# A change to a kernel

A Trainium2 kernel in Tile for eight cores. Each change is traced through the code before it is run; then its result is given, and at the end why.

## The inputs

From the reference program:

~~~python
D_MODEL = 2048
BATCH = 1
SEQ = 512
DEPTH = 1
CHUNK = 64
CONV_WIDTH = D_MODEL
CONV_K = 3
SSM_WIDTH = D_MODEL // 2
SSM_GROUP = 16
SSM_GROUPS = SSM_WIDTH // SSM_GROUP
SSM_STATE = 64
DT_MIN = 0.001
DT_MAX = 0.1
RMS_EPS = 1e-6
_SIZES = (CONV_WIDTH, CONV_WIDTH, CONV_WIDTH, CONV_WIDTH,
          SSM_WIDTH, SSM_WIDTH,
          D_MODEL, D_MODEL)
N_IN = int(sum(_SIZES))
SPLITS = tuple(int(s) for s in np.cumsum(_SIZES)[:-1])
D_MIX = D_MODEL
WIDTH_A = D_MIX // 2
WIDTH_B = D_MIX - WIDTH_A
CHUNK_2 = 128
HEADS_A = 8
DH_A = WIDTH_A // HEADS_A
HEADS_B = 16
DH_B = WIDTH_B // HEADS_B
Q_BLOCK = 128
EPS = 1e-6
SPLIT_SIZES = (WIDTH_A, WIDTH_A, WIDTH_A, WIDTH_B, WIDTH_B, WIDTH_B, WIDTH_B, HEADS_B)
D_IN = sum(SPLIT_SIZES)
_drawn_inputs = setup_float32
def setup_float32(seed=0):
    out = dict(first_inputs(seed))
    for name, value in second_inputs(seed + 1).items():
        if name != "x":
            out[name + "_2"] = value
    return out
def setup_float32(seed=0):
    import zlib
    import numpy as np
    out = dict(_drawn_inputs(seed))
    spreads = {}
    factors = {'norm_g': 5.152,
     'a_re': 64.0,
     'a_im': 64.0,
     'log_dt': 64.0,
     'b_re': 64.0,
     'b_im': 64.0,
     'c_re': 64.0,
     'c_im': 64.0,
     'b_glu': 200.0,
     'b_ada_2': 4.881,
     'ln_v_b_2': 8.0,
     'd_skip': 3.435,
     'w_glu': 4.84,
     'w_out_b': 2.993}
    for name, (base, spread) in spreads.items():
        noise = np.random.default_rng([zlib.crc32(name.encode()), seed]).standard_normal(out[name].shape)
        drawn = base * np.exp(spread * noise) if base else spread * noise
        out[name] = __import__('jax').numpy.asarray(drawn.astype(out[name].dtype))
    for name, factor in factors.items():
        out[name] = (out[name] * factor).astype(out[name].dtype)
    return out
def setup_inputs():
    return {k: jnp.asarray(v).astype(jnp.bfloat16) for k, v in setup_float32(0).items()}
~~~

## The kernel

This version passes the check below. Parts that the changes do not touch are left out, as marked.

~~~python
import math
import numpy as np
import concourse.bass as bass
from concourse import mybir
_AX = ("core_a", "core_b", "hbm")
def input_shard_spec():
    col3 = (None, None, _AX)
    grp = (None, _AX, None)
    return {
        "x": col3, "norm_g": (None, _AX),
        "conv_w": col3, "w_out_a": col3, "w_glu": col3, "w_out_b": col3, "w_o": col3, "w_out_2": col3,
        "a_re": grp, "a_im": grp, "log_dt": (None, _AX),
        "b_re": (None, _AX, None, None), "b_im": (None, _AX, None, None),
        "c_re": (None, _AX, None, None), "c_im": (None, _AX, None, None),
        "d_skip": grp, "b_glu": (None, _AX), "final_g": (_AX,),
        "norm_g_2": (None, _AX), "ln_v_g_2": (None, _AX), "ln_v_b_2": (None, _AX),
        "w_s_2": (None, _AX, None, None), "b_s_2": (None, _AX, None), "b_f_2": (None, _AX),
        "final_g_2": (_AX,),
    }
def kernel(tc, ins, outs):
    nc = tc.nc
    BF, F32 = mybir.dt.bfloat16, mybir.dt.float32
    A = mybir.AluOpType
    ACT = mybir.ActivationFunctionType
    X = mybir.AxisListType.X
    V, S, G, T, SY = nc.vector, nc.scalar, nc.gpsimd, nc.tensor, nc.sync
    out = outs[0]
    GRP = [list(range(8))]
    D, EPS, TWO_PI = 2048, 1e-6, 6.283184
    MAGIC = 12582912.0
# ... lines 31 to 46 left out
    with es:
# ... lines 48 to 53 left out
        ET = mybir.EngineType
        es.enter_context(tc.manual_schedule(engines={ET.PE, ET.DVE, ET.Activation, ET.SP, ET.Pool}))
        def acc(shape, dt=F32):
            return pacc.tile(shape, dt, name="acc", tag="acc")
        def aux(shape, dt=F32):
            return paux.tile(shape, dt, name="aux", tag="aux")
        def sb(shape, dt, name, tag=None, bufs=None):
            kw = {}
            if bufs:
                kw["bufs"] = bufs
            return ap_.tile(shape, dt, name=name, tag=tag or name, **kw)
        def table(name):
            S.preload_act_table_set(name)
        xs = sb([128, 4, 256], BF, "xs", tag="xq")
        SY.dma_start(out=xs[:], in_=ins["x"][0].rearrange("(k p) n -> p k n", p=128))
        cb = cp.tile([128, 448], BF, name="cb")
        S.dma_start(out=cb[:, 0:192], in_=cb_d[:, 0:192])
        gcb = cp.tile([128, 2], BF, name="gcb")
        S.dma_start(out=gcb[:], in_=ins["norm_g"][0].rearrange("(b p) -> p b", p=128))
        pid = SY.partition_id()
        def slab(i):
            return wp.tile([128, 16, 258 if i == 5 else 256], BF, name="w", tag="w%d" % i)
        def wcol(src, off, n):
            return src[0, :, bass.ds(pid * n + off, n)].rearrange("(k p) n -> p k n", p=128)
        def wfull(src):
            return src[0].rearrange("(k p) n -> p k n", p=128)
# ... lines 80 to 84 left out
        prow2 = cp.tile([8, 128], BF, name="prow2")
        SY.dma_start(out=prow2[0:4, :], in_=ins["a_re"][0].rearrange("(q a) p -> q (a p)", a=2))
        SY.dma_start(out=prow2[4:8, :], in_=ins["a_im"][0].rearrange("(q a) p -> q (a p)", a=2))
        ldt = cp.tile([4, 2], BF, name="ldt")
        SY.dma_start(out=ldt[:], in_=ins["log_dt"][0].rearrange("(q a) -> q a", a=2))
        prow = cp.tile([64, 128], BF, name="prow")
# ... lines 91 to 98 left out
        cf = cp.tile([128, 580], F32, name="cf")
        epst = cp.tile([128, 2], F32, name="epst")
        uf, blk16, glm, gpm = cf[:, 0:128], cf[:, 128:256], cf[:, 256:384], cf[:, 384:388]
        identf, iota = cf[:, 388:516], cf[:, 516:580]
        epsc = epst[:, 0:1]
# ... lines 104 to 107 left out
        table("natural_log_exp_and_others")
        p_wz = acc([128, 512])
        def warm(n):
            for _ in range(n):
                T.matmul(p_wz[:], lhsT=wz[:, 0:128], rhs=wz[:], start=True, stop=True)
        warm(5)
        ssq = sb([128, 4], F32, "ssq")
        xsj = sb([128, 256], BF, "xsj", tag="bt")
        for k in range(4):
            S.activation(xsj[:], xs[:, k], ACT.Square, accum_out=ssq[:, k:k + 1])
        gcol = cp.tile([128, 2], F32, name="gcol")
# ... lines 119 to 121 left out
        hT = gp_.tile([128, 8, 2, 512], BF, name="hT", tag="gA")
        sxg = gp_.tile([128, 8, 4], F32, name="sxg")
        shg = gp_.tile([128, 8, 2], F32, name="shg")
        ybg = gp_.tile([128, 8, 512], BF, name="ybg")
        yag = gp_.tile([128, 8, 2, 512], BF, name="yag", tag="gB")
        yb2g = gp_.tile([128, 8, 512], BF, name="yb2g")
        def bc(cc, i, dst, src, pat):
            cc.remote_dma_broadcast_einops(dst, src, remote_sem=cc.sems[i], repeat=pat)
            cc.wait_inc(cc.sems[i], 16, acquire=[dst])
        _ctx = es.enter_context(contextlib.ExitStack())
        cc = _ctx.enter_context(tc.collective(replica_groups=GRP, shared_outs=[hT[:], sxg[:], shg[:], ybg[:], yag[:], yb2g[:]], sems=10))
        for c in range(2):
            p_x = aux([128, 4, 128], BF)
            for k in range(4):
                T.transpose(p_x[:, k], xs[:, k, 128 * c:128 * c + 128], identb)
            for hh in range(2):
                o = slice(256 * hh, 256 * hh + 256)
                V.tensor_scalar(hown[:, c, o], p_x[:, 2 * hh:2 * hh + 2].rearrange("p k t -> p (k t)"), gcol[:, c:c + 1], None, A.mult)
                bc(cc, 2 * c + hh, hT[:, :, c, o], hown[:, c, o], "R p t -> S p R t")
# ... lines 141 to 148 left out
        bre = cp.tile([128, 4, 16], BF, name="bre")
        bim = cp.tile([128, 4, 16], BF, name="bim")
        SY.dma_start(out=bre[:], in_=ins["b_re"][0].rearrange("g p c -> (g p) c").rearrange("(q r) c -> r q c", r=128))
        SY.dma_start(out=bim[:], in_=ins["b_im"][0].rearrange("g p c -> (g p) c").rearrange("(q r) c -> r q c", r=128))
        SY.dma_start(out=prow[26:32, :], in_=ins["conv_w"][0].rearrange("k (b p) -> (k b) p", p=128))
        SY.dma_start(out=prow[32:33, :], in_=ins["d_skip"][0].rearrange("g c -> (g c)").unsqueeze(0))
        SY.dma_start(out=prow[33:34, :], in_=ins["b_glu"][:, :])
        SY.dma_start(out=prow[0:16, :], in_=ins["c_2"][0].rearrange("(r p) -> r p", p=128))
        def gated_slab(i):
            t = slab(i)
            V.tensor_copy(t[0:1, 0, 0:1], hown[0:1, 1, 511:512])
            return t
# ... lines 161 to 171 left out
        cfb = cp.tile([128, 388], BF, name="cfb")
        SY.dma_start(out=cfb[:], in_=cf_d[:, :])
        cld = cp.tile([128, 2, 2, 64], BF, name="cld")
        for ri, nm in ((0, "c_re"), (1, "c_im")):
            for cpy in range(2):
                SY.dma_start(out=cld[:, ri, cpy, :], in_=ins[nm][0].rearrange("g c p -> (g c) p"))
        SY.dma_start(out=w_uz[:, :, 128:256], in_=wcol(ins["w_in"], 9216, 128))
        w_bg = gated_slab(3)
        SY.dma_start(out=w_bg[:, :, 0:256], in_=wcol(ins["w_in"], 2048, 256))
        w_ad = []
        def load_ad(s):
            t = slab(0) if s == 2 else gated_slab((4, 6)[s])
            SY.dma_start(out=t[:, :, 0:256], in_=wcol(ins["w_ada_2"], 2048 * s, 256))
            w_ad.append(t)
# ... lines 186 to 194 left out
        bad_bc = cp.tile([128, 256], BF, name="bad_bc")
        SY.dma_start(out=bad_bc[:], in_=ins["b_ada_2"][0, bass.ds(pid * 256 + 4096, 256)].unsqueeze(0).partition_broadcast(128))
        fg_bc = cp.tile([128, 256], BF, name="fg_bc")
        SY.dma_start(out=fg_bc[:], in_=ins["final_g"][:].unsqueeze(0).partition_broadcast(128))
        fg2_bc = cp.tile([128, 256], BF, name="fg2_bc")
        SY.dma_start(out=fg2_bc[:], in_=ins["final_g_2"][:].unsqueeze(0).partition_broadcast(128))
        lnb_bc = cp.tile([128, 128], BF, name="lnb_bc")
        SY.dma_start(out=lnb_bc[:], in_=ins["ln_v_b_2"][:, :].partition_broadcast(128))
        bf_bc = cp.tile([128, 2], BF, name="bf_bc")
        SY.dma_start(out=bf_bc[:], in_=ins["b_f_2"][:, :].partition_broadcast(128))
        wsl = cp.tile([128, 128], BF, name="wsl")
        SY.dma_start(out=wsl[:], in_=ins["w_s_2"][0, 0])
        bsr = cp.tile([1, 128], BF, name="bsr")
# ... lines 208 to 224 left out
        def load_late(src, which):
# ... lines 226 to 233 left out
            elif which == "g2":
                late["g2"] = slab(3)
                V.tensor_copy(late["g2"][0:1, 0, 0:1], src)
                for q in range(2):
                    SY.dma_start(out=late["g2"][:, 8 * q:8 * q + 8, 0:128], in_=wcol(ins["w_in_2"], 6144, 128)[:, 8 * q:8 * q + 8])
            else:
                late["w2"] = slab(4)
                V.tensor_copy(late["w2"][0:1, 0, 0:1], src)
                for q in range(2):
                    SY.dma_start(out=late["w2"][:, 8 * q:8 * q + 8, 0:256], in_=wfull(ins["w_out_2"])[:, 8 * q:8 * q + 8])
        def proj(w, coff):
            ps = acc([128, 512])
            for kt in range(16):
                T.matmul(ps[:], lhsT=w[:, kt, coff:coff + 128], rhs=hT[:, kt // 2, kt % 2, :], start=(kt == 0), stop=(kt == 15))
            return ps
        ps_v = [acc([128, 512]) for _ in range(2)]
        def v_piece(c, hh):
            o = slice(256 * hh, 256 * hh + 256)
            for b in range(2):
                for r in range(8):
                    T.matmul(ps_v[b][:, o], lhsT=w_v[:, 2 * r + c, 128 * b:128 * b + 128], rhs=hT[:, r, c, o],
                             start=(r + c + hh == 0), stop=(r + c == 8), skip_group_check=True)
        v_piece(0, 0)
        p_pt = aux([128, 8], BF)
        T.transpose(p_pt[:], prow2[:], identb[0:8, 0:8])
        V.tensor_copy(cf[:, 388:516], identb)
        V.tensor_copy(cf[:, 516:580], cb[:, 128:192])
        ldrow = cp.tile([4, 2, 64], BF, name="ldrow")
        V.tensor_copy(ldrow[:], ldt[:].unsqueeze(2).to_broadcast([4, 2, 64]))
        pc = cp.tile([128, 8], F32, name="pc")
        V.tensor_copy(pc[:], p_pt[:])
        p_ld = aux([128, 4], BF)
        T.transpose(p_ld[:], ldrow[:].rearrange("g a p -> g (a p)"), identb[0:4, 0:4])
        v_piece(0, 1)
# ... lines 268 to 271 left out
        V.tensor_reduce(sx[:], sxg[:].rearrange("p r k -> p k r"), X, A.add)
        S.activation(sx[:], sx[:], ACT.Ln, scale=1.0 / D, bias=epsc)
        S.activation(sx[:], sx[:], ACT.Exp, scale=-0.5)
        xr = sb([128, 4], F32, "xr")
        V.tensor_tensor(xr[:], ar, dtt[:], A.mult)
        fr1 = sb([128, 4], F32, "fr1")
        V.scalar_tensor_tensor(fr1[:], ai, 1.0 / (2.0 * math.pi), dtt[:], A.mult, A.mult)
        xm = sb([128, 9, 4], F32, "xm")
        V.tensor_tensor(xm[:], iota[:, 0:9].unsqueeze(2).to_broadcast([128, 9, 4]),
                        xr[:].unsqueeze(1).to_broadcast([128, 9, 4]), A.mult)
        mag = sb([128, 9, 4], F32, "mag")
        S.activation(mag[:], xm[:], ACT.Exp)
        table("silu_and_others")
        th = sb([128, 4], F32, "th")
        S.activation(th[:], xr[:], ACT.Tanh, scale=0.5)
        sxs = sb([128, 2, 4], BF, "sxs")
        mg_t = sb([128, 2, 296], F32, "mg_t", tag="t4b")
        s4 = sb([128, 4], F32, "s4")
        def turns(ap, scr):
            V.tensor_scalar(scr, ap, MAGIC, MAGIC, A.add, A.subtract)
            yield
            V.tensor_tensor(ap, ap, scr, A.subtract)
        def weave(*gens):
            gens = list(gens)
            while gens:
                for g in list(gens):
                    try:
                        next(g)
                    except StopIteration:
                        gens.remove(g)
# ... lines 302 to 306 left out
        def angles():
# ... lines 308 to 310 left out
            yield
            V.tensor_tensor(ang[:, 0, 0:36].rearrange("p (t g) -> p t g", g=4), iota[:, 0:9].unsqueeze(2).to_broadcast([128, 9, 4]),
                            fr1[:].unsqueeze(1).to_broadcast([128, 9, 4]), A.mult)
            V.tensor_scalar(ang[:, 0, 292:296], fr1[:], 0.5, None, A.mult)
            yield from turns(fr8[:], s4[:])
            yield
            V.tensor_tensor(ang[:, 0, 36:292].rearrange("p (g n) -> p g n", g=4), iota.unsqueeze(1).to_broadcast([128, 4, 64]),
                            fr8[:].unsqueeze(2).to_broadcast([128, 4, 64]), A.mult)
            yield
            V.tensor_scalar(ang[:, 1, :], ang[:, 0, :], 0.25, None, A.add)
            yield
            yield from turns(ang[:], mg_t[:])
        def split2(dst, src):
            V.tensor_copy(dst[:, 0], src)
            V.tensor_tensor(dst[:, 1], src, dst[:, 0], A.subtract)
        def bcast_rows(ps, hl, n):
            for k in range(n):
                for w in range(2):
                    T.matmul(ps[:, 128 * k:128 * k + 128], lhsT=hl[:, w, k:k + 1].to_broadcast([128, 128]), rhs=identb,
                             start=(k + w == 0), stop=(w == 1), skip_group_check=True)
        def scales():
            V.tensor_copy(sxs[:, 0], sx[:])
            yield
            V.tensor_tensor(sxs[:, 1], sx[:], sxs[:, 0], A.subtract)
            yield
# ... lines 336 to 350 left out
        v_piece(1, 0)
        p_rx = aux([128, 512])
        bcast_rows(p_rx, sxs, 4)
        rx = sb([128, 512], F32, "rx")
        S.copy(rx[:], p_rx[:])
        rx2 = sb([128, 512], F32, "rx2", tag="hown")
        S.activation(rx2[:], p_rx[:], ACT.Square)
        trg = sb([128, 2, 296], F32, "trg")
        S.activation(trg[:], ang[:], ACT.Sin, scale=TWO_PI)
        v_piece(1, 1)
        rho = sb([128, 4, 2, 64], F32, "rho")
        G.tensor_copy(rho[:].rearrange("p g r n -> p g (r n)"), mag[:, 8, :].unsqueeze(2).to_broadcast([128, 4, 128]))
        G.memset(rho[:, :, :, 0:1], 0.0)
        er = sb([128, 9, 4], F32, "er")
        ei = sb([128, 9, 4], F32, "ei")
        V.tensor_tensor(er[:], mag[:], trg[:, 1, 0:36].rearrange("p (t g) -> p t g", g=4), A.mult)
        V.tensor_tensor(ei[:], mag[:], trg[:, 0, 0:36].rearrange("p (t g) -> p t g", g=4), A.mult)
        lr = sb([128, 4], F32, "lr")
        cm1 = sb([128, 4], F32, "cm1")
        V.tensor_tensor(lr[:], em1[:], trg[:, 1, 4:8], A.mult)
        V.scalar_tensor_tensor(cm1[:], trg[:, 0, 292:296], -2.0, trg[:, 0, 292:296], A.mult, A.mult)
        V.tensor_tensor(lr[:], lr[:], cm1[:], A.add)
        li = ei[:, 1, :]
        qr = sb([128, 4], F32, "qr")
        qi = sb([128, 4], F32, "qi")
        V.tensor_tensor(qi[:], li, ar, A.mult)
        V.tensor_tensor(s4b[:], li, ai, A.mult)
        V.tensor_tensor(qr[:], lr[:], ar, A.mult)
        V.tensor_tensor(s4[:], lr[:], ai, A.mult)
        V.tensor_tensor(qr[:], qr[:], s4b[:], A.add)
        V.tensor_tensor(qi[:], qi[:], s4[:], A.subtract)
        V.tensor_tensor(qr[:], qr[:], den[:], A.mult)
        V.tensor_tensor(qi[:], qi[:], den[:], A.mult)
        b4 = lambda t: t.unsqueeze(2).to_broadcast([128, 4, 16])
        brr = sb([128, 4, 16], F32, "brr")
        bri = sb([128, 4, 16], F32, "bri")
        s64 = sb([128, 2, 4, 16], F32, "s64")
        V.tensor_tensor(bri[:], b4(qr[:]), bim[:], A.mult)
        V.tensor_tensor(s64[:, 0], b4(qi[:]), bre[:], A.mult)
        V.tensor_tensor(brr[:], b4(qr[:]), bre[:], A.mult)
        V.tensor_tensor(s64[:, 1], b4(qi[:]), bim[:], A.mult)
        V.tensor_tensor(bri[:], bri[:], s64[:, 0], A.add)
        V.tensor_tensor(brr[:], brr[:], s64[:, 1], A.subtract)
        e8 = lambda t: t[:, 0:8, :].unsqueeze(3).to_broadcast([128, 8, 4, 16])
        b8 = lambda t: t[:].unsqueeze(1).to_broadcast([128, 8, 4, 16])
        ba1 = sb([128, 8, 4, 16], F32, "ba1", tag="t4a")
        ba2 = sb([128, 8, 4, 16], F32, "ba2", tag="t4b")
        bap = sb([128, 2, 8, 4, 16], F32, "bap", tag="um")
        G.tensor_tensor(bap[:, 0], e8(er), b8(bri), A.mult)
        G.tensor_tensor(bap[:, 1], e8(ei), b8(brr), A.mult)
        G.tensor_tensor(bap[:, 0], bap[:, 0], bap[:, 1], A.add)
        V.tensor_tensor(ba1[:], e8(er), b8(brr), A.mult)
        V.tensor_tensor(ba2[:], e8(ei), b8(bri), A.mult)
        V.tensor_tensor(ba1[:], ba1[:], ba2[:], A.subtract)
        vs = sb([128, 2, 512], BF, "vs")
        for b in range(2):
            V.tensor_tensor(vs[:, b], ps_v[b][:], rx2[:], A.mult)
        for ri, src in ((0, ba1[:]), (1, bap[:, 0])):
            for a in range(2):
                sl = slice(64 * a, 64 * a + 64)
                S.copy(baz[sl, :, ri, :, a, :], src[sl])
        bazf = baz[:].rearrange("p t r g a c -> p t r (g a c)")
        sinn = trg[:, 0, 36:292].rearrange("p (g n) -> p g n", g=4)
        cosn = trg[:, 1, 36:292].rearrange("p (g n) -> p g n", g=4)
        cn = sb([128, 2, 512], BF, "cn")
        ya = sb([128, 2, 512], BF, "ya")
        V.tensor_copy(cf[:, 0:388], cfb[:])
        for b in range(2):
            ps = proj(w_cg, 128 * b)
            V.tensor_tensor(cv[:, b, 2:514], ps[:], vs[:, b], A.mult)
        p_pt2 = aux([128, 64], BF)
        T.transpose(p_pt2[:], prow[:], identb[0:64, 0:64])
        qc = cp.tile([128, 34], F32, name="qc")
        S.copy(qc[:], p_pt2[:, 0:34])
        cwh = sb([128, 6], F32, "cwh")
        V.tensor_scalar(cwh[:], qc[:, 26:32], 0.5, None, A.mult)
        bgh = sb([128, 1], F32, "bgh")
        V.tensor_scalar(bgh[:], qc[:, 33:34], 0.5, None, A.mult)
        cwc = lambda k, b: cwh[:, 2 * k + b:2 * k + b + 1]
        for b in range(2):
            S.activation(cn[:, b], cv[:, b, 0:512], ACT.Copy, scale=cwc(0, b))
        cnd = sb([128, 16], F32, "cnd")
        S.activation(cnd[:], qc[:, 0:16], ACT.Tanh, scale=0.5)
        def conv(b):
            V.scalar_tensor_tensor(cn[:, b], cv[:, b, 1:513], cwc(1, b), cn[:, b], A.mult, A.add)
            V.scalar_tensor_tensor(cn[:, b], cv[:, b, 2:514], cwc(2, b), cn[:, b], A.mult, A.add)
            G.tensor_tensor(cn[:, b], cn[:, b], rx[:], A.mult)
        conv(0)
        conv(1)
        cndb = sb([128, 16], BF, "cndb")
        V.tensor_scalar(cnd[:], cnd[:], 0.5, 0.5, A.mult, A.add)
        um = sb([128, 4, 512], BF, "um")
        ut = sb([128, 64, 8], BF, "ut")
        utf = ut[:].rearrange("p n j -> p (n j)")
        ps_u = proj(w_uz, 0)
        V.tensor_tensor(utf, ps_u[:], rx[:], A.mult)
        V.tensor_tensor(cndb[:], cnd[:], qc[:, 0:16], A.mult)
        for g in range(4):
            if g % 2:
                S.activation(um[:, g], utf, ACT.Copy, scale=gpm[:, g:g + 1])
            else:
                V.tensor_scalar(um[:, g], utf, gpm[:, g:g + 1], None, A.mult)
        bt = sb([128, 2, 8, 128], BF, "bt")
        for ri in range(2):
            p_bt = aux([128, 8, 128], BF)
            for t in range(8):
                T.transpose(p_bt[:, t], bazf[:, t, ri], identb)
            if ri == 0:
                V.tensor_copy(bt[:, ri], p_bt[:])
            else:
                S.copy(bt[:, ri], p_bt[:])
        ctb = sb([128, 2, 128], BF, "ctb")
        p_ct = aux([128, 2, 128], BF)
        for ri in range(2):
            T.transpose(p_ct[:, ri], cld[:, ri].rearrange("p a b -> p (a b)"), identb)
        V.tensor_copy(ctb[:, 0], p_ct[:, 0])
        V.tensor_scalar(ctb[:, 1], p_ct[:, 1], -1.0, None, A.mult)
        ps_z = proj(w_uz, 128)
        zth = sb([128, 512], BF, "zth", tag="sgz", bufs=2)
        zr = sb([128, 512], F32, "zr", tag="zr0")
        V.tensor_tensor(zr[:], ps_z[:], rx[:], A.mult)
        S.activation(zth[:], zr[:], ACT.Tanh, scale=0.5)
        zbs = sb([128, 512], BF, "zbs")
        umv = um[:].rearrange("p g (n j) -> p g n j", j=8)
        p_v = aux([128, 4, 2, 64])
        for g in range(4):
            for ri in range(2):
                for j in range(8):
                    T.matmul(p_v[:, g, ri], lhsT=bt[:, ri, 7 - j], rhs=umv[:, g, :, j], start=(j == 0), stop=(j == 7))
        ctm = sb([128, 2, 128], F32, "ctm")
        G.tensor_tensor(ctm[:], ctb[:], glm.unsqueeze(1).to_broadcast([128, 2, 128]), A.mult)
        cow = sb([128, 2, 4, 16], F32, "cow")
        ctv = ctm[:].rearrange("p r (g a c) -> p r g a c", g=4, a=2)
        G.tensor_tensor(cow[:], ctv[:, :, :, 0], ctv[:, :, :, 1], A.add)
        cmx = sb([128, 4, 2, 8, 2, 16], BF, "cmx")
        co = lambda ri: cow[:, ri].unsqueeze(2).to_broadcast([128, 4, 8, 16])
        e9 = lambda t: t[:, 1:9, :].rearrange("p j g -> p g j").unsqueeze(3).to_broadcast([128, 4, 8, 16])
        c1s = []
        for ri, (i1, i2, op) in enumerate(((0, 1, A.add), (1, 0, A.subtract))):
            c1 = sb([128, 4, 8, 16], F32, "c1", tag=("t4a", "t4b")[ri])
            c2 = sb([128, 4, 8, 16], F32, "c2", tag="zr1")
            G.tensor_tensor(c1[:], co(i1), e9(er), A.mult)
            G.tensor_tensor(c2[:], co(i2), e9(ei), A.mult)
            G.tensor_tensor(c1[:], c1[:], c2[:], op)
            c1s.append(c1)
        sv = sb([128, 4, 2, 64], F32, "sv")
        s2 = sb([128, 4, 2, 64], F32, "s2", tag="hown")
        V.tensor_tensor(sv[:], p_v[:], cosn.unsqueeze(2).to_broadcast([128, 4, 2, 64]), A.mult)
        V.tensor_tensor(s2[:, :, 0], p_v[:, :, 1], sinn, A.mult)
        V.tensor_tensor(s2[:, :, 1], p_v[:, :, 0], sinn, A.mult)
        V.tensor_tensor(sv[:, :, 0], sv[:, :, 0], s2[:, :, 0], A.add)
        V.tensor_tensor(sv[:, :, 1], sv[:, :, 1], s2[:, :, 1], A.subtract)
        ss = sb([128, 4, 2, 64], F32, "ss", tag="ang")
        fl = lambda t: t[:].rearrange("p g r n -> p (g r n)")
        V.tensor_tensor_scan(fl(ss), fl(rho), fl(sv), 0.0, A.mult, A.add)
        kl = sb([128, 8, 128], BF, "kl")
        dg0 = sb([128, 128], F32, "dg0", tag="shb")
        for hh in range(2):
            p_k = aux([128, 4, 128])
            for t in range(4):
                for ri in range(2):
                    T.matmul(p_k[:, t], lhsT=bazf[:, 4 * hh + t, ri], rhs=ctb[:, ri], start=(ri == 0), stop=(ri == 1))
            S.copy(kl[:, 4 * hh:4 * hh + 4], p_k[:])
        G.tensor_scalar(dg0[:], identf, qc[:, 32:33], None, A.mult)
        G.tensor_tensor(kl[:], kl[:], blk16.unsqueeze(1).to_broadcast([128, 8, 128]), A.mult)
        G.tensor_tensor(kl[:, 0], kl[:, 0], dg0[:], A.add)
        for ri in range(2):
            for a in range(2):
                S.activation(cmx[:, :, ri, :, a, :], c1s[ri][:], ACT.Copy, scale=glm[:, 16 * a:16 * a + 1])
        p_m = aux([128, 6])
        def ada_mv(s):
            for b in range(2):
                for kt in range(16):
                    T.matmul(p_m[:, 2 * s + b:2 * s + b + 1], lhsT=w_ad[s][:, kt, 128 * b:128 * b + 128], rhs=cndb[:, kt:kt + 1],
                             start=(kt == 0), stop=(kt == 15), skip_group_check=True)
        for b in range(2):
            ps = proj(w_bg, 128 * b)
            ada_mv(b)
            if b == 0:
                V.tensor_tensor(sv[:], ss[:], cosn.unsqueeze(2).to_broadcast([128, 4, 2, 64]), A.mult)
                V.tensor_tensor(s2[:, :, 0], ss[:, :, 1], sinn, A.mult)
                V.tensor_tensor(s2[:, :, 1], ss[:, :, 0], sinn, A.mult)
                V.tensor_tensor(sp[:, :, 0, 1:64], sv[:, :, 0, 0:63], s2[:, :, 0, 0:63], A.subtract)
                V.tensor_tensor(sp[:, :, 1, 1:64], sv[:, :, 1, 0:63], s2[:, :, 1, 0:63], A.add)
            V.tensor_tensor(cn[:, b], ps[:], cn[:, b], A.mult)
        V.scalar_tensor_tensor(zbs[:], zth[:], 1.0, zr[:], A.add, A.mult)
        md = sb([128, 4], F32, "md")
        V.tensor_tensor(md[:], p_m[:, 0:4], qc[:, 20:24], A.add)
        bc(cc, 8, shg[:], md[:, 0:2], "R p b -> S p R b")
        coef = sb([128, 2], F32, "coef")
        V.tensor_scalar(coef[:], md[:, 2:4], 1.0, None, A.add)
        V.tensor_tensor(coef[:], coef[:], qc[:, 16:18], A.mult)
        V.tensor_tensor(coef[:], coef[:], qc[:, 18:20], A.mult)
        p_y = aux([128, 64, 8])
        for t in range(8):
            T.matmul(p_y[:, :, t:8], lhsT=kl[:, t], rhs=ut[:, :, 0:8 - t], start=(t == 0), stop=False, skip_group_check=True)
        def za(b):
            ps = proj(w_za, 128 * b)
            zt = sb([128, 512], BF, "zt", tag="sgz", bufs=2)
            zr = sb([128, 512], F32, "zr", tag=("zr1", "zr0")[b])
            V.tensor_tensor(zr[:], ps[:], rx[:], A.mult)
            S.activation(zt[:], zr[:], ACT.Tanh, scale=0.5)
            zp = sb([128, 512], BF, "zp", tag=("yb2", "sgl")[b])
            V.scalar_tensor_tensor(zp[:], zt[:], 1.0, zr[:], A.add, A.mult)
            V.tensor_tensor(ya[:, b], zp[:], cn[:, b], A.mult)
            bc(cc, 4 + b, yag[:, :, b], ya[:, b], "R p t -> S p R t")
        za(0)
        ada_mv(2)
        ghl = sb([128, 2, 2], BF, "ghl")
        split2(ghl, p_m[:, 4:6])
        for g in range(4):
            for j in range(8):
                for ri in range(2):
                    T.matmul(p_y[32 * g:32 * g + 32, :, j], lhsT=cmx[:, g, ri, j].rearrange("p a c -> p (a c)"), rhs=sp[:, g, ri],
                             start=False, stop=(ri == 1 and j == 7), skip_group_check=True, tile_position=(0, 32 * g))
        yb = sb([128, 512], BF, "yb")
        table("gelu_apprx_tanh_and_others")
        S.activation(yb[:], p_y[:].rearrange("p n j -> p (n j)"), ACT.Gelu_apprx_tanh)
        bc(cc, 6, ybg[:], yb[:], "R p t -> S p R t")
        za(1)
        p_g = aux([128, 256])
        bcast_rows(p_g, ghl, 2)
        gate = sb([128, 256], F32, "gate")
        V.tensor_tensor(gate[:], p_g[:], bad_bc[:], A.add)
        sga = sb([128, 2, 512], BF, "sga")
        sgb = sb([128, 2, 512], BF, "sgb")
        def sgate(dst, w, b):
            ps = proj(w, 128 * b)
            zr = sb([128, 512], F32, "zr", tag=("zr1", "zr0")[b])
            V.tensor_tensor(zr[:], ps[:], rx[:], A.mult)
            S.activation(dst[:, b], zr[:], ACT.Tanh, scale=0.5)
        p_w = aux([128, 128], BF)
        T.transpose(p_w[:], wsl[:], identb)
        wt = sb([128, 128], BF, "wt")
        V.tensor_tensor(wt[:], p_w[:], uf, A.mult)
        sgate(sga, w_ga, 0)
        sgate(sga, w_ga, 1)
        ps = acc([128, 512])
        for r in range(8):
            T.matmul(ps[:], lhsT=w_gl[:, r, 0:128], rhs=ybg[:, r], start=(r == 0), stop=(r == 7))
        sgl = sb([128, 512], BF, "sgl")
        S.activation(sgl[:], ps[:], ACT.Tanh, scale=0.5, bias=bgh[:])
        V.scalar_tensor_tensor(sgl[:], sgl[:], 1.0, yb[:], A.add, A.mult)
        yb2 = sb([128, 512], BF, "yb2")
        V.scalar_tensor_tensor(yb2[:], sgl[:], 0.25, zbs[:], A.mult, A.mult)
        bc(cc, 7, yb2g[:], yb2[:], "R p t -> S p R t")
        p_b = aux([128, 128])
        T.matmul(p_b[:], lhsT=lnb_bc[:], rhs=wt[:], start=True, stop=False)
        T.matmul(p_b[:], lhsT=onesb[0:1, :], rhs=bsr[:], start=False, stop=True)
        btl = sb([128, 128], F32, "btl")
        V.tensor_scalar(btl[:], p_b[:], 0.5, None, A.mult)
# ... lines 602 to 606 left out
        mg = gp_.tile([128, 2, 2, 8, 256], BF, name="mg", tag="gA")
        h2g = gp_.tile([128, 2, 2, 8, 258], BF, name="h2g")
        stg = gp_.tile([128, 2, 8, 4], F32, name="stg")
        cc = _ctx.enter_context(tc.collective(replica_groups=GRP, shared_outs=[mg[:], h2g[:], stg[:]], sems=10))
        mo = sb([128, 2, 2, 256], BF, "mo", tag="t4b")
        for h in range(2):
            tk = slice(256 * h, 256 * h + 256)
            pas, pbs = [], []
            for b in range(2):
                pa = acc([128, 256])
                for k in range(2):
                    for r in range(8):
# ... lines 619 to 621 left out
            for b in range(2):
                pb = acc([128, 256])
                for r in range(8):
                    T.matmul(pb[:], lhsT=w_ob[:, r, 128 * b:128 * b + 128], rhs=yb2g[:, r, tk], start=(r == 0), stop=(r == 7))
# ... lines 626 to 636 left out
        FB = ((w_qk, 0), (w_qk, 128), (late["ug"], 0), (late["ug"], 128))
# ... lines 638 to 645 left out
        def shift_a():
            p_s = aux([128, 4])
            for i, o in enumerate((0, 130)):
                for kt in range(16):
                    T.matmul(p_s[:, i:i + 1], lhsT=w_nv[:, kt, o:o + 128], rhs=sht[:, kt:kt + 1], start=(kt == 0), stop=(kt == 15))
            for kt in range(16):
                T.matmul(p_s[:, 2:4], lhsT=sht[:, kt:kt + 1].to_broadcast([128, 128]), rhs=w_nv[:, kt, 128:130], start=(kt == 0), stop=(kt == 15))
            split2(shl, p_s[:, 0:2])
            V.tensor_tensor(shb[:, 128:130], p_s[:, 2:4], bf_bc[:], A.add)
        def shift_b():
            p_sh = aux([128, 256])
            bcast_rows(p_sh, shl, 2)
            S.copy(shb[:, 0:128], p_sh[:, 0:128])
            S.copy(shb[:, 130:258], p_sh[:, 128:256])
        x1 = [sb([128, 512], BF, "x1", tag=("zr0", "zr1")[b]) for b in range(2)]
        h2o = sb([128, 2, 2, 256], BF, "h2o", tag="kl")
        sqs = [sb([128, 2, 2, 256], BF, "sq", tag=("sv", "ang")[h]) for h in range(2)]
        def w_o(h, b):
            tk = slice(256 * h, 256 * h + 256)
            ps = acc([128, 256])
            for k in range(2):
                for r in range(8):
                    T.matmul(ps[:], lhsT=w_wo[:, 2 * r + k, 128 * b:128 * b + 128], rhs=mg[:, h, k, r],
                             start=(r + k == 0), stop=(r + k == 8))
            V.scalar_tensor_tensor(x1[b][:, tk], ps[:], 0.5, xotf[:, b, tk], A.mult, A.add)
            V.tensor_scalar(h2o[:, h, b], x1[b][:, tk], coef[:, b:b + 1], None, A.mult)
            bc(cc, 4 + 2 * h + b, h2g[:, h, b, :, 0:256], h2o[:, h, b], "R p t -> S p R t")
            S.activation(sqs[h][:, 0, b], x1[b][:, tk], ACT.Square)
            S.activation(sqs[h][:, 1, b], x1[b][:, tk], ACT.Square, scale=qc[:, 16 + b:17 + b])
        def w_o_stats(h):
            p_st = aux([128, 4])
            for t in range(2):
                for q in range(2):
                    for b in range(2):
                        T.matmul(p_st[:, 2 * t + q:2 * t + q + 1], lhsT=sqs[h][:, q, b, 128 * t:128 * t + 128], rhs=onesb[:, 0:1],
                                 start=(b == 0), stop=(b == 1))
            sto = sb([128, 4], F32, "sto", bufs=2)
            V.tensor_copy(sto[:], p_st[:])
            bc(cc, 8 + h, stg[:, h], sto[:], "R p s -> S p R s")
# ... lines 685 to 687 left out
        FB = FB + ((late["g2"], 0),)
# ... lines 689 to 705 left out
        def rsq(x, shape, E, n=3):
# ... lines 707 to 710 left out
            for it in range(n):
                E.tensor_tensor(u[:], y[:], y[:], A.mult)
                yield
                if E is V:
                    V.scalar_tensor_tensor(u[:], u[:], -0.5, x, A.mult, A.mult)
                    yield
                    V.scalar_tensor_tensor(x if it == n - 1 else y[:], u[:], 1.5, y[:], A.add, A.mult)
                    yield
                else:
                    E.tensor_tensor(u[:], u[:], x, A.mult)
                    E.tensor_scalar(u[:], u[:], -0.5, 1.5, A.mult, A.add)
                    E.tensor_tensor(x if it == n - 1 else y[:], u[:], y[:], A.mult)
        R1 = lambda tb: rs1[:, tb // 2, tb % 2, 0:1]
        RR = lambda tb: rs1[:, tb // 2, tb % 2, 1:2]
# ... lines 725 to 742 left out
        def stats2(h):
            p_r = aux([128, 256])
            bcast_rows(p_r, dgs[h], 2)
            S.copy(rb[:, 256 * h:256 * h + 256], p_r[:])
# ... lines 747 to 749 left out
        def nv_mm(h, t):
            ps = acc([128, 258])
            for k in range(2):
                for r in range(8):
                    T.matmul(ps[:], lhsT=h2g[:, h, k, r, 128 * t:128 * t + 128], rhs=w_nv[:, 2 * r + k],
                             start=(r + k == 0), stop=(r + k == 8))
            return ps
        def nv_ev(h, t, ps):
            tb = 2 * h + t
            tv, gv_ = tvs[h], gvs[h]
            V.scalar_tensor_tensor(tv[:, t], ps[:, 0:130], RR(tb), shb[:, 0:130], A.mult, A.add)
            V.scalar_tensor_tensor(vn[:, tb], ps[:, 130:258], RR(tb), shb[:, 130:258], A.mult, A.add)
            S.activation(gv_[:, t], tv[:, t, 0:128], ACT.Gelu, accum_out=lst[h][:, t, 0:1])
            sj = sb([128, 128], BF, "sj", tag="ctb")
            S.activation(sj[:], gv_[:, t], ACT.Square, accum_out=lst[h][:, t, 1:2])
            if t == 1:
                bc(cc, h, lng[:, h], lst[h][:].rearrange("p t s -> p (t s)"), "R p s -> S p R s")
        def fm_mm(h, i):
            w, o = FB[i]
            n = 256 if h else 257
            ps = acc([128, n])
            for k in range(2):
                for r in range(8):
                    T.matmul(ps[:], lhsT=w[:, 2 * r + k, o:o + 128], rhs=h2g[:, h, k, r, 0:n], start=(r + k == 0), stop=(r + k == 8))
            if h == 0:
                V.tensor_copy(bfm[:, i:i + 1], ps[:, 256:257])
                if i == 0:
                    V.tensor_scalar(bfm[:, 5:6], ps[:, 256:257], -0.125, None, A.mult)
                if i > 2:
                    V.tensor_scalar(bfh[:, i:i + 1], ps[:, 256:257], 0.5, None, A.mult)
            return ps
        def fm_t(h, i, ps):
            t = sb([128, 256], F32, "fmt", tag=("ut", "sp", "sgl")[i % 3])
            V.tensor_tensor(t[:], ps[:, 0:256], rb[:, 256 * h:256 * h + 256], A.mult)
            return t
        def q_ev(h, ps):
            t = fm_t(h, 0, ps)
            for hd in range(2):
                hs = slice(64 * hd, 64 * hd + 64)
                S.activation(qz[hs, hd, 256 * h:256 * h + 256], t[hs], ACT.Identity, scale=-0.125, bias=bfm[hs, 5:6])
        def k_ev(h, ps):
            t = fm_t(h, 1, ps)
            S.activation(kt_[:, 256 * h:256 * h + 256], t[:], ACT.Identity, bias=bfm[:, 1:2])
        quads = [sb([128, 4, 256], F32, "quad", tag=("um", "xq")[h]) for h in range(2)]
        yos = [sb([128, 2, 256], BF, "yo", tag=("yb2", "zbs")[h]) for h in range(2)]
        def u_ev(h, ps):
            t = fm_t(h, 2, ps)
            S.activation(quads[h][:, 0], t[:], ACT.Gelu, bias=bfm[:, 2:3])
        def ga1(h, ps):
            t = fm_t(h, 3, ps)
            S.activation(quads[h][:, 1], t[:], ACT.Tanh, scale=0.5, bias=bfh[:, 3:4])
            return t
        def ga2(h, t):
            qd = quads[h]
            V.tensor_scalar(qd[:, 2], t[:], bfm[:, 3:4], None, A.add)
            V.scalar_tensor_tensor(qd[:, 2], qd[:, 1], 1.0, qd[:, 2], A.add, A.mult)
            V.tensor_tensor(qd[:, 0], qd[:, 0], qd[:, 2], A.mult)
        def gb1(h, ps):
            qd = quads[h]
            t = fm_t(h, 4, ps)
            S.activation(qd[:, 1], t[:], ACT.Tanh, scale=0.5, bias=bfh[:, 4:5])
            return t
        def gb2(h, t, mid=None):
            qd = quads[h]
            V.tensor_scalar(qd[:, 3], t[:], bfm[:, 4:5], None, A.add)
            if mid:
                mid()
            V.scalar_tensor_tensor(qd[:, 3], qd[:, 1], 1.0, qd[:, 3], A.add, A.mult)
        mns, vls, mus, mxs = {}, {}, {}, {}
        def forget_a(h):
            zf = tvs[h][:, :, 128:130]
            mn = sb([128, 2, 2], F32, "mn", bufs=2)
            V.scalar_tensor_tensor(mn[:], zf, -1.0, zf, A.mult, A.min)
            S.activation(mn[:], mn[:], ACT.Exp)
            S.activation(mn[:], mn[:], ACT.Ln, bias=epst[:, 1:2])
            V.tensor_scalar(zf, zf, 0.0, None, A.min)
            mns[h] = mn
        def forget_m(h):
            zf, mn = tvs[h][:, :, 128:130], mns[h]
            V.tensor_tensor(mn[:], zf, mn[:], A.subtract)
            mh = sb([128, 2, 2, 2], BF, "mh", bufs=2)
            V.tensor_copy(mh[:, 0], mn[:])
            V.tensor_tensor(mh[:, 1], mn[:], mh[:, 0], A.subtract)
            mns[h] = mh
        def forget_b(h):
            mh = mns[h]
            p_f = aux([128, 2, 2, 128])
            for t in range(2):
                for hd in range(2):
                    for w in range(2):
                        T.matmul(p_f[:, t, hd], lhsT=mh[:, w, t, hd:hd + 1].to_broadcast([128, 128]), rhs=cfb[:, 0:128],
                                 start=(w == 0), stop=(w == 1))
            for t in range(2):
                a0 = 256 * h + 128 * t
                if a0 == 0:
                    S.copy(nf[:, :, 0:128], p_f[:, 0])
                    continue
                for hd in range(2):
                    S.activation(nf[:, hd, a0:a0 + 128], p_f[:, t, hd], ACT.Identity, bias=nf[:, hd, a0 - 1:a0])
        def sgu(h, E):
            ls = sb([128, 2, 2], F32, "ls", bufs=2)
            V.tensor_reduce(ls[:].rearrange("p t s -> p (t s)"), lng[:, h].rearrange("p r s -> p s r"), X, A.add)
            yield
            mu = sb([128, 2], F32, "mu", bufs=2)
            E.tensor_scalar(mu[:], ls[:, :, 0], 1.0 / 1024, None, A.mult)
            yield
            vr = sb([128, 2], F32, "vr", bufs=2)
            E.tensor_tensor(vr[:], mu[:], mu[:], A.mult)
            yield
            E.tensor_scalar(ls[:, :, 1], ls[:, :, 1], 1.0 / 1024, None, A.mult)
            E.tensor_tensor(vr[:], ls[:, :, 1], vr[:], A.subtract)
            yield
            E.tensor_scalar(vr[:], vr[:], 0.0, EPS, A.max, A.add)
            yield
            yield from rsq(vr[:], [128, 2], E)
            mus[h] = (mu, vr)
        def sgu_v(h):
            mu, vr = mus[h]
            vls[h] = []
            for t in range(2):
                vl = sb([128, 128], BF, "vl", bufs=2)
                V.tensor_scalar(vl[:], gvs[h][:, t], mu[:, t:t + 1], vr[:, t:t + 1], A.subtract, A.mult)
                vls[h].append(vl)
        def sgu2(h):
            ps = aux([128, 256])
            for t in range(2):
                T.matmul(ps[:, 128 * t:128 * t + 128], lhsT=vls[h][t][:], rhs=wt[:], start=True, stop=True)
            mx_ = sb([128, 2, 128], F32, "mx_")
            V.scalar_tensor_tensor(mx_[:], ps[:].rearrange("p (t c) -> p t c", t=2), lg5[:],
                                   btl[:].unsqueeze(1).to_broadcast([128, 2, 128]), A.mult, A.add)
            mxs[h] = mx_
        def sgu3(h):
            mx_ = mxs[h]
            V.tensor_tensor(yos[h][:, 0], mx_[:].rearrange("p t c -> p (t c)"), quads[h][:, 0], A.mult)
            bc(cc, 2 + 2 * h, yg[:, h, 0], yos[h][:, 0], "R p t -> S p R t")
        prs, sms, ons = {}, {}, {}
        def att_l(qb):
            K = 128 * (qb + 1)
            prs[qb] = sb([128, 2, 512], BF, "pr", tag=("t4a", "hown")[qb % 2])
            sms[qb] = sb([128, 4], F32, "sm", bufs=2)
            for hd in range(2):
                hs = slice(64 * hd, 64 * hd + 64)
                ps = acc([128, 512])
                T.matmul(ps[:, 0:K], lhsT=qz[:, hd, 128 * qb:128 * qb + 128], rhs=kt_[:, 0:K], start=True, stop=False, skip_group_check=True)
                T.matmul(ps[:, K - 128:K], lhsT=identb, rhs=cmask, start=False, stop=True, skip_group_check=True)
                lg = sb([128, 512], F32, "lg", tag=("ang", "trg")[hd])
                mx = sms[qb][:, hd:hd + 1]
                sm = sms[qb][:, 2 + hd:3 + hd]
                V.tensor_tensor_reduce(lg[:, 0:K], ps[:, 0:K], nf[:, hd, 0:K], 1.0, 3.0e38, A.add, A.min, mx)
                S.activation(prs[qb][:, hd, 0:K], lg[:, 0:K], ACT.Exp, scale=-1.0, bias=mx, accum_out=sm)
        ptl = {}
        def att_t(qb):
            ptl[qb] = []
            V.reciprocal(sms[qb][:, 2:4], sms[qb][:, 2:4])
            for hd in range(2):
                pt = aux([128, 4, 128], BF)
                for kb in range(qb + 1):
                    T.transpose(pt[:, kb], prs[qb][:, hd, 128 * kb:128 * kb + 128], identb)
                pts = sb([128, 4, 128], BF, "pts", tag=("kl", "rho")[hd])
                (S.copy if hd and qb > 2 else V.tensor_copy)(pts[:, 0:qb + 1], pt[:, 0:qb + 1])
                ptl[qb].append(pts)
        def att_v(qb):
            on = sb([128, 128], BF, "on", bufs=2)
            po = aux([128, 128])
            for hd in range(2):
                hs = slice(64 * hd, 64 * hd + 64)
                for kb in range(qb + 1):
                    T.matmul(po[:, hs], lhsT=ptl[qb][hd][:, kb], rhs=vn[:, kb, hs], start=(kb == 0), stop=(kb == qb))
            V.scalar_tensor_tensor(on[:].rearrange("p (h d) -> p h d", h=2), po[:].rearrange("p (h d) -> p h d", h=2), 0.5,
                                   sms[qb][:, 2:4].unsqueeze(2).to_broadcast([128, 2, 64]), A.mult, A.mult)
            ons[qb] = on
        def att_f(qb):
            h, t = qb // 2, qb % 2
            o = slice(128 * t, 128 * t + 128)
            p_o = aux([128, 128], BF)
            T.transpose(p_o[:], ons[qb][:], identb)
            V.tensor_tensor(yos[h][:, 1, o], p_o[:], quads[h][:, 3, o], A.mult)
            bc(cc, (3, 14, 5, 15)[qb], yg[:, h, 1, :, o], yos[h][:, 1, o], "R p t -> S p R t")
        pfin = {}
        def w2(tb, a):
            h, t = tb // 2, tb % 2
            first = tb not in pfin
            if first:
                pfin[tb] = acc([128, 256])
            for r in range(8):
                T.matmul(pfin[tb][:], lhsT=yg[:, h, a, r, 128 * t:128 * t + 128], rhs=w_w2[:, 8 * a + r, 0:256],
                         start=(first and r == 0), stop=(not first and r == 7))
        def run(g):
            for _ in g:
                pass
        pays, sos, oos = {}, {}, {}
        def final_a(tb):
            ps = pfin[tb]
            x2 = sb([128, 256], F32, "x2", tag="sgz", bufs=2)
            V.tensor_tensor(x2[:], ps[:], x1n[:, tb], A.add)
            pay = sb([128, 256], BF, "pay", bufs=2)
            sj2 = sb([128, 256], BF, "sj2", tag="ctb")
            ps2 = sb([128, 1], F32, "ps2", bufs=2)
            S.activation(sj2[:], x2[:], ACT.Square, accum_out=ps2[:])
            V.tensor_tensor(pay[:], x2[:], fg2_bc[:], A.mult)
            pays[tb] = (pay, ps2)
        def final_b(tb):
            pay, ps2 = pays[tb]
            bc(cc, 10 + tb, osg[:, tb], ps2[:], "R p c -> S p (R c)")
            bc(cc, 6 + tb, og[:, tb], pay[:], "R p c -> S p R c")
        def final(tb):
            final_a(tb)
            final_b(tb)
        def out_scale(tb):
            so = sb([128, 1], F32, "so", bufs=2)
            V.tensor_reduce(so[:], osg[:, tb], X, A.add)
            if tb == 0:
                G.tensor_scalar(so[:], so[:], 1.0 / D, EPS, A.mult, A.add)
                run(rsq(so[:], [128, 1], G, 2))
            else:
                S.activation(so[:], so[:], ACT.Ln, scale=1.0 / D, bias=epsc)
                S.activation(so[:], so[:], ACT.Exp, scale=-0.5)
            sos[tb] = so
        def out_part(tb, q, E, n=4):
            if tb not in oos:
                oos[tb] = sb([128, 8, 256], BF, "oo", tag=("um", "bt", "xq", "baz")[tb])
            oo, so = oos[tb], sos[tb]
            sl = slice(n * q, n * q + n)
            if E is V:
                V.tensor_scalar(oo[:, sl], og[:, tb, sl], so[:], None, A.mult)
            else:
                S.activation(oo[:, sl], og[:, tb, sl], ACT.Copy, scale=so[:])
            SY.dma_start(out=out[0, 128 * tb:128 * tb + 128, 256 * n * q:256 * n * (q + 1)],
                         in_=oo[:, sl].rearrange("p r c -> p (r c)"))
        def gate_w2(i):
            G.tensor_tensor(w_w2[:, 2 * i:2 * i + 2, 0:256], w_w2[:, 2 * i:2 * i + 2, 0:256],
                            gate[:].unsqueeze(1).to_broadcast([128, 2, 256]), A.mult)
        def resid(tb):
            p_xn = aux([128, 256], BF)
            for b in range(2):
                T.transpose(p_xn[:, 128 * b:128 * b + 128], x1[b][:, 128 * tb:128 * tb + 128], identb)
            S.activation(x1n[:, tb], p_xn[:], ACT.Copy, scale=R1(tb))
            G.tensor_tensor(x1n[:, tb], x1n[:, tb], fg_bc[:], A.mult)
        table("gelu_and_others")
        run(stats(0))
        ps0 = nv_mm(0, 0)
        w_o_stats(1)
        _ctx.close()
        yg = gp_.tile([128, 2, 2, 8, 256], BF, name="yg", tag="gB")
        og = gp_.tile([128, 4, 8, 256], BF, name="og", tag="gA")
        osg = gp_.tile([128, 4, 8], F32, name="osg")
        lng = gp_.tile([128, 2, 8, 4], F32, name="lng")
        cc = _ctx.enter_context(tc.collective(replica_groups=GRP, shared_outs=[yg[:], og[:], osg[:], lng[:]], sems=16))
        nv_ev(0, 0, ps0)
        nv_ev(0, 1, nv_mm(0, 1))
        psu = fm_mm(0, 2)
        stats2(0)
        u_ev(0, psu)
        table("natural_log_exp_and_others")
        forget_a(0)
        table("exp_and_others")
        psq = fm_mm(0, 0)
        gate_w2(0)
        gate_w2(1)
        forget_m(0)
        q_ev(0, psq)
        psk = fm_mm(0, 1)
        k_ev(0, psk)
        weave(stats(1), sgu(0, V))
        sgu_v(0)
        for i in range(2, 8):
            gate_w2(i)
        psa = fm_mm(0, 3)
        forget_b(0)
        ga2(0, ga1(0, psa))
        psb = fm_mm(0, 4)
        stats2(1)
        att_l(0)
        gb2(0, gb1(0, psb))
        psn = nv_mm(1, 0)
        sgu2(0)
        sgu3(0)
        att_l(1)
        psn1 = nv_mm(1, 1)
        att_t(0)
        table("gelu_and_others")
        nv_ev(1, 0, psn)
        psu = fm_mm(1, 2)
        nv_ev(1, 1, psn1)
        att_v(0)
        att_t(1)
        u_ev(1, psu)
        table("natural_log_exp_and_others")
        forget_a(1)
        table("exp_and_others")
        psq = fm_mm(1, 0)
        resid(0)
        resid(1)
        att_f(0)
        run(sgu(1, G))
        att_v(1)
        q_ev(1, psq)
        forget_m(1)
        psk = fm_mm(1, 1)
        att_f(1)
        k_ev(1, psk)
        forget_b(1)
        resid(2)
        resid(3)
        w2(0, 0)
        sgu_v(1)
        w2(0, 1)
        sgu2(1)
        final(0)
        att_l(3)
        out_scale(0)
        att_l(2)
        psa = fm_mm(1, 3)
        ta_ = ga1(1, psa)
        att_t(3)
        out_part(0, 0, S)
        ga2(1, ta_)
        sgu3(1)
        psb = fm_mm(1, 4)
        att_v(3)
        tb_ = gb1(1, psb)
        out_part(0, 1, S)
        att_t(2)
        gb2(1, tb_)
        w2(1, 0)
        att_f(3)
        att_v(2)
        w2(1, 1)
        att_f(2)
        final(1)
        table("natural_log_exp_and_others")
        w2(3, 0)
        w2(3, 1)
        final(3)
        out_scale(1)
        out_part(1, 0, V)
        w2(2, 0)
        w2(2, 1)
        final(2)
        out_part(1, 1, V)
        out_scale(3)
        out_part(3, 0, V)
        out_part(3, 1, V)
        out_scale(2)
        for q in range(4):
            out_part(2, q, V, 2)
        _ctx.close()
~~~

## The check

Each version is built for the chip and then run in the instruction-level simulator with its race detector on. The run must end, and the outputs must be finite and agree with the reference within bounds. A version can fail by a data race, a semaphore race, a deadlock, NaN or inf, wrong values, a read of memory that it has not written, or a refusal by the build. The simulator fills memory that was never written with NaN and refuses most reads of bytes that still belong to an earlier tile. Tile gives a tile its slot at its first write; tiles of one tag take their slots in the order in which the code first writes them, while other ready work may be reordered; a deadlock over slots is found when the kernel is built.

## Change 1, to the kernel above

~~~diff
--- before.py
+++ after.py
@@ -439,17 +439,11 @@
         conv(1)
         cndb = sb([128, 16], BF, "cndb")
         V.tensor_scalar(cnd[:], cnd[:], 0.5, 0.5, A.mult, A.add)
-        um = sb([128, 4, 512], BF, "um")
         ut = sb([128, 64, 8], BF, "ut")
         utf = ut[:].rearrange("p n j -> p (n j)")
         ps_u = proj(w_uz, 0)
         V.tensor_tensor(utf, ps_u[:], rx[:], A.mult)
         V.tensor_tensor(cndb[:], cnd[:], qc[:, 0:16], A.mult)
-        for g in range(4):
-            if g % 2:
-                S.activation(um[:, g], utf, ACT.Copy, scale=gpm[:, g:g + 1])
-            else:
-                V.tensor_scalar(um[:, g], utf, gpm[:, g:g + 1], None, A.mult)
         bt = sb([128, 2, 8, 128], BF, "bt")
         for ri in range(2):
             p_bt = aux([128, 8, 128], BF)
@@ -471,12 +465,13 @@
         V.tensor_tensor(zr[:], ps_z[:], rx[:], A.mult)
         S.activation(zth[:], zr[:], ACT.Tanh, scale=0.5)
         zbs = sb([128, 512], BF, "zbs")
-        umv = um[:].rearrange("p g (n j) -> p g n j", j=8)
         p_v = aux([128, 4, 2, 64])
-        for g in range(4):
-            for ri in range(2):
-                for j in range(8):
-                    T.matmul(p_v[:, g, ri], lhsT=bt[:, ri, 7 - j], rhs=umv[:, g, :, j], start=(j == 0), stop=(j == 7))
+        for ri in range(2):
+            for j in range(8):
+                for g in range(4):
+                    gs = slice(32 * g, 32 * g + 32)
+                    T.matmul(p_v[:, g, ri], lhsT=bt[gs, ri, 7 - j], rhs=ut[gs, :, j], start=(ri + j + g == 0), stop=(j == 7),
+                             skip_group_check=True, tile_position=(32 * g, 0))
         ctm = sb([128, 2, 128], F32, "ctm")
         G.tensor_tensor(ctm[:], ctb[:], glm.unsqueeze(1).to_broadcast([128, 2, 128]), A.mult)
         cow = sb([128, 2, 4, 16], F32, "cow")
@@ -1038,8 +1033,6 @@
         forget_a(1)
         table("exp_and_others")
         psq = fm_mm(1, 0)
-        resid(0)
-        resid(1)
         att_f(0)
         run(sgu(1, G))
         att_v(1)
@@ -1049,8 +1042,8 @@
         att_f(1)
         k_ev(1, psk)
         forget_b(1)
-        resid(2)
-        resid(3)
+        resid(0)
+        resid(1)
         w2(0, 0)
         sgu_v(1)
         w2(0, 1)
@@ -1077,6 +1070,8 @@
         w2(1, 1)
         att_f(2)
         final(1)
+        resid(3)
+        resid(2)
         table("natural_log_exp_and_others")
         w2(3, 0)
         w2(3, 1)
~~~

### Trace

1. Hunks in order.
 a) `um` and its four masked copies (two on ScalarE, two on VectorE) are removed. This touches tag "um", `gpm` and `utf`.
 b) `umv` is removed and the `p_v` loops are re-nested as ri, j, g. Operands become `bt[gs, ri, 7 - j]` and `ut[gs, :, j]`, with `tile_position=(32 * g, 0)`, `start` only at ri+j+g == 0, and `skip_group_check=True`. This touches one aux PSUM tile.
 c) `resid(0)` and `resid(1)` leave the place before `att_f(0)`.
 d) `resid(2)` and `resid(3)` before `w2(0, 0)` become `resid(0)` and `resid(1)`.
 e) `resid(3)` and `resid(2)` are added after `final(1)`. Hunks c to e touch aux slots, `x1`, `x1n` and the T, S and G queues.

2. Removal of `um`: does any reader of it remain? Its only reader was `umv`, which goes in the same diff. Tag "um" is then held by `bap`, `quads[0]` and `oos[0]`. `bap` is 2·8·4·16·4 = 4096 bytes, `quads[0]` is 4·256·4 = 4096 and `oos[0]` is 8·256·2 = 4096, so the slot size is unchanged. `quads[0]` now follows `bap`, whose last printed reader is `S.copy(baz[sl, :, ri, :, a, :], src[sl])`, long before `u_ev(0, psu)`. That closes without a cycle.

3. Arithmetic of the new product. `bazf` has columns (g a c) = 4·2·16 = 128, and `T.transpose(p_bt[:, t], bazf[:, t, ri], identb)` puts them on partitions, so rows 32g to 32g+31 of `bt` belong to g. `ut` is channel by (n, j), with channels in the same order. The old code scaled `utf` by column g of `gpm` over all 128 rows; if that column is the indicator of 32 rows, a contraction over those 32 rows gives the same sum. The filling of `gpm` comes through `cfb` from `cf_d`, whose construction is left out. The name and the new slice agree, but the printed lines do not prove it. Rows of zeros would have contributed exact zeros, so no rounding matter arises beyond order.

4. Operand shapes. For g = 0, 1 and 3, `bt[gs, ri, 7 - j]` is [32, 128] at partitions 0, 32 and 96, and `ut[gs, :, j]` is [32, 64] with step 8 elements. Both start at the same partition, which matches row tile 32g. The output `p_v[:, g, ri]` is [128, 64] from partition 0, so column position 0 agrees. `ut` is written by `V.tensor_tensor(utf, ps_u[:], rx[:], A.mult)` and `bt` by the two copies from `p_bt`, all ahead of the loop. The operands are legal.

5. Accumulation bits. `p_v` is 4·2·64·4 = 2048 bytes per partition, exactly one bank. The first trip (ri 0, j 0, g 0) has `start=True` and clears the bits of all four quadrants, since M = 128. Trip g = 1 writes columns 128 to 191 with clear bits, so it overwrites; g = 2 and 3 likewise. At j = 1 the bits are set and the product adds. At ri = 1, j = 0 the columns of ri 1 are still clear and are overwritten. The last trip, ri 1, j 7, g 3, adds. Taken in sequence, the bits are right, and `skip_group_check` suits the interleaving.

6. Do the interleaved trips run in sequence? Trips g = 0, 1, 2, 3 use row tiles 0, 32, 64 and 96 and follow each other directly. Their outputs are columns 0–63, 128–191, 256–319 and 384–447 of the same bank and the same four quadrants. Per the Trainium skill (TensorE: Matmul & The Clock Gate), matmuls in distinct row groups run concurrently, starting about 4 ns apart; in-order start and end leaves their streaming overlapped. With 64 columns each, the overlap covers most of the stream.

7. Is that overlap allowed on one bank? Per the Trainium skill (PSUM — Partial Sum Buffer), different row tiles cannot access one PSUM bank at the same time, software must order them, and two such writes into one bank × quadrant raise the collision error, at four or more fp32 columns each. Disjoint columns do not help, as the rule goes by bank × quadrant. Here 64 columns are written per trip, so the pattern is squarely inside it.

8. Does some line order them? All 64 matmuls sit on `T`. Tile gives two TensorE instructions only queue order on a bank, which is not enough across row tiles, and here all four share `p_v`. No wait, other engine or other instruction stands between trips g and g+1. By contrast the passing `p_y` matmuls use `tile_position=(0, 32 * g)`: column tiles writing disjoint quadrants, with the same rows. Their legality does not carry over. The suspicion stands: unordered row-tile writes to one bank, first between g = 0 and g = 1.

9. Moved `resid`. `final(0)` reads `x1n[:, 0]` and `final(1)` reads `x1n[:, 1]`; `resid(0)` and `resid(1)` precede `w2(0, 0)`. `final(3)` and `final(2)` come after `resid(3)` and `resid(2)`. Every slice is written before its read.

10. Inputs of the moved calls. `x1` holds tags "zr0" and "zr1", and no later printed tile takes them. `R1(tb)` reads `rs1`, which `stats` handles in partly omitted lines; both `stats` calls still precede all four calls. The Copy activations need no special table set. Each `p_xn` is transposed and then read by one `S.activation`, so its aux slot frees without waiting on a later `T` instruction. On G, `resid(0)` now follows `sgu(1, G)`, and `resid(3)` follows `out_scale(0)`; neither earlier G block waits on a later `resid`. No cycle appears.

11. Weighing. Steps 2, 4, 5, 9 and 10 close. Step 3 rests partly on an omitted constant and would show as wrong values only after the loop has run. Step 8 is met earlier and follows from the printed issue order on any schedule that keeps the `T` queue. The forecast is a PSUM bank conflict in the `p_v` loop; the remaining doubt is whether the race detector treats row tiles of one engine as unordered.

Verdict before the run: it fails with a data race (chance of passing: 24 in 100).

### Result

The version failed with a data race.

~~~text
concourse.bass_interp.WorkerRaceCondition: Worker process crashed during simulation: 1 (exit code 1), 2 (exit code 1), 3 (exit code 1), 4 (exit code 1), 5 (exit code 1), 6 (exit code 1), 7 (exit code 1), 8 (exit code 1)
Worker 1 raised bass_rust.PsumBankConflict: PSUM bank conflict (core 0): PE WRITE(aux_592) and the earlier PE WRITE(aux_592) both use PSUM bank 7, partitions 0-31, and nothing orders them: the earlier instruction is PE instruction #356 and engine PE is only synchronized with PE instructions through #318. PSUM collision: two Tensor Engine matmuls from different row tiles (stationary operands at SBUF partitions 0 and 32, tiling mode 32x128) write the same PSUM bank quadrant (partitions 0-127 and 0-127) without ordering. The PE array runs different row tiles of one tiling mode concurrently; on tr [cut]
Prior Instruction I-593 :  PE Matmult wait:S[Activation_88]>=23 out=[dt.float32@aux_592_set:[[512, 128], [1, 64]]] in=[dt.bfloat16@ut_523_set:[[512, 32], [8, 64]], dt.bfloat16@bt_543_set+896:[[2048, 32], [1, 128]]] start_tensor_calc=True stop_tensor_calc=False tile_size=(32, 128) tile_position=(0, 0) ldweights=False  layer=timed_kernel
Current Instruction I-594 :  PE Matmult out=[dt.float32@aux_592_set+128:[[512, 128], [1, 64]]] in=[dt.bfloat16@ut_523_set+16384:[[512, 32], [8, 64]], dt.bfloat16@bt_543_set+66432:[[2048, 32], [1, 128]]] start_tensor_calc=False stop_tensor_calc=False tile_size=(32, 128) tile_position=(32, 0) ldweights=False  layer=timed_kernel
Prior Instruction Traceback:
File "kernel.py", line 473, in kernel
T.matmul(p_v[:, g, ri], lhsT=bt[gs, ri, 7 - j], rhs=ut[gs, :, j], start=(ri + j + g == 0), stop=(j == 7),
~~~

## Trying a fix

Step 8 found this: I-593 at row tile 0 and I-594 at row tile 32 both write `aux_592`, bank 7, with nothing ordering them. Each row tile needs its own PSUM tile; `p_m` beside `p_y` proves two aux slots, so pairs of `g` are used.

~~~diff
--- before.py
+++ after.py
@@ -466,11 +466,20 @@
         S.activation(zth[:], zr[:], ACT.Tanh, scale=0.5)
         zbs = sb([128, 512], BF, "zbs")
-        p_v = aux([128, 4, 2, 64])
-        for ri in range(2):
-            for j in range(8):
-                for g in range(4):
-                    gs = slice(32 * g, 32 * g + 32)
-                    T.matmul(p_v[:, g, ri], lhsT=bt[gs, ri, 7 - j], rhs=ut[gs, :, j], start=(ri + j + g == 0), stop=(j == 7),
-                             skip_group_check=True, tile_position=(32 * g, 0))
+        sv = sb([128, 4, 2, 64], F32, "sv")
+        s2 = sb([128, 4, 2, 64], F32, "s2", tag="hown")
+        for gp in range(2):
+            p_v = [aux([128, 2, 64]) for _ in range(2)]
+            for ri in range(2):
+                for j in range(8):
+                    for gi in range(2):
+                        g = 2 * gp + gi
+                        gs = slice(32 * g, 32 * g + 32)
+                        T.matmul(p_v[gi][:, ri], lhsT=bt[gs, ri, 7 - j], rhs=ut[gs, :, j], start=(j == 0), stop=(j == 7),
+                                 skip_group_check=True, tile_position=(32 * g, 0))
+            for gi in range(2):
+                g = 2 * gp + gi
+                V.tensor_tensor(sv[:, g], p_v[gi][:], cosn[:, g].unsqueeze(1).to_broadcast([128, 2, 64]), A.mult)
+                V.tensor_tensor(s2[:, g, 0], p_v[gi][:, 1], sinn[:, g], A.mult)
+                V.tensor_tensor(s2[:, g, 1], p_v[gi][:, 0], sinn[:, g], A.mult)
         ctm = sb([128, 2, 128], F32, "ctm")
         G.tensor_tensor(ctm[:], ctb[:], glm.unsqueeze(1).to_broadcast([128, 2, 128]), A.mult)
@@ -489,9 +498,4 @@
             G.tensor_tensor(c1[:], c1[:], c2[:], op)
             c1s.append(c1)
-        sv = sb([128, 4, 2, 64], F32, "sv")
-        s2 = sb([128, 4, 2, 64], F32, "s2", tag="hown")
-        V.tensor_tensor(sv[:], p_v[:], cosn.unsqueeze(2).to_broadcast([128, 4, 2, 64]), A.mult)
-        V.tensor_tensor(s2[:, :, 0], p_v[:, :, 1], sinn, A.mult)
-        V.tensor_tensor(s2[:, :, 1], p_v[:, :, 0], sinn, A.mult)
         V.tensor_tensor(sv[:, :, 0], sv[:, :, 0], s2[:, :, 0], A.add)
         V.tensor_tensor(sv[:, :, 1], sv[:, :, 1], s2[:, :, 1], A.subtract)
~~~

Neighbouring row tiles now write different banks. A later pair that takes a used slot waits for its VectorE reads, which wait for the earlier matmuls, so reuse is ordered. Two aux slots suffice because the reads precede the next pair in code. At most one group is open per bank. Remaining risks are the omitted `gpm` values and the moved `resid` calls, which the first fault hid; both look likely to hold. Chance of passing: 86 in 100.

The patched version passed the check.

The run confirms that separate PSUM tiles for the two row tiles of a pair, with the VectorE reads between the pairs, satisfy the check; the patched version was not run on a chip. This cures the fault. It gives up the overlap of four row tiles for two, and the second pair may wait for a slot. The moved `resid` calls passed along with it, but no run tested them alone.

## Why change 1 failed

The deciding rule is in the Trainium skill (PSUM — Partial Sum Buffer): different row tiles may not write one bank quadrant at the same time, and disjoint columns do not help. Before the change every `p_v` matmul contracted over all 128 partitions, so no two row tiles met in the bank. A chip would be harmed: the skill reports error 1004 at four or more columns per matmul, and 64 are written here.

The trace in hindsight. The forecast was right. Steps 6 to 8 decided it. The result settles step 11's doubt whether the detector treats row tiles of one engine as unordered; it does.

Recounted, 2048 bytes, 64 matmuls and columns 0–63, 128–191, 256–319 and 384–447 hold.

Step 3 rested partly on the omitted filling of `cf_d`; the patched version keeps the same 32-row slices and passed, so that doubt is settled for this check. Step 10 rested partly on omitted lines of `stats`; the patched version keeps the moved `resid` calls and passed.

To carry over. When a matmul is split into row tiles by slicing its operands' partitions, check that matmuls of different row tiles of one tiling mode that nothing orders never write the same PSUM bank and quadrant; queue order and disjoint columns do not protect them.
